# Rework of the kernel's tail: second layer norm's last half-row block interleaved with the deferred mLSTM state product

A Trainium2 kernel in Tile, reviewed for correctness before it was run.

## The reference

~~~python
import jax, jax.numpy as jnp
from jax import lax
import numpy as np
D_MODEL = 1024
BATCH = 1
SEQ = 512
DEPTH = 1
DEC_BATCH = 8
DEC_SEQ = 1
PAST_LEN = 4096
PAGE_SIZE = 128
N_META = 16
CHUNK = 128
ML_HEADS = 4
ML_DK = D_MODEL // ML_HEADS
ML_DV = D_MODEL // ML_HEADS
RT_HEADS = 4
RT_DK = D_MODEL // RT_HEADS
RT_DV = D_MODEL // RT_HEADS
ML_W = ML_HEADS * ML_DV
RT_W = RT_HEADS * RT_DV
D_FF = ((-(-8 * D_MODEL // 3) + 255) // 256) * 256
ROPE_BASE = 10000.0
ALPHA = (2 * DEPTH) ** 0.25
BETA = (8 * DEPTH) ** -0.25
LN_EPS = 1e-5
SPLIT_SIZES = (ML_HEADS * ML_DK, ML_HEADS * ML_DK, ML_W, ML_W, ML_HEADS, ML_HEADS,
               RT_HEADS * RT_DK, RT_HEADS * RT_DK, RT_W, RT_W, D_MODEL, D_MODEL)
D_IN = sum(SPLIT_SIZES)
kernel_name = "mlstm_retention_gated_hybrid_step"
def _starts():
    return [int(s) for s in np.cumsum((0,) + SPLIT_SIZES)]
def layer_norm(x, g, b):
    xf = x.astype(jnp.float32)
    mu = jnp.mean(xf, axis=-1, keepdims=True)
    var = jnp.mean(jnp.square(xf - mu), axis=-1, keepdims=True)
    return ((xf - mu) * lax.rsqrt(var + LN_EPS) * g.astype(jnp.float32) + b.astype(jnp.float32)).astype(x.dtype)
def to_heads(t, n_heads):
    b_, l_, _ = t.shape
    return t.reshape(b_, l_, n_heads, -1).transpose(0, 2, 1, 3)
def head_norm_merge(h, g):
    n_heads, d = h.shape[1], h.shape[3]
    mu = jnp.mean(h, axis=-1, keepdims=True)
    var = jnp.mean(jnp.square(h - mu), axis=-1, keepdims=True)
    h = (h - mu) * lax.rsqrt(var + LN_EPS) * g.astype(jnp.float32).reshape(n_heads, 1, d)
    b_, _, l_, _ = h.shape
    return h.transpose(0, 2, 1, 3).reshape(b_, l_, n_heads * d)
def rotary(t, pos):
    d = t.shape[-1]
    inv = ROPE_BASE ** (-jnp.arange(0, d, 2, dtype=jnp.float32) / d)
    ang = pos[:, None] * inv[None, :]
    cos, sin = jnp.cos(ang), jnp.sin(ang)
    t1, t2 = t[..., : d // 2], t[..., d // 2:]
    return jnp.concatenate([t1 * cos - t2 * sin, t1 * sin + t2 * cos], axis=-1)
def mlstm_step(carry, xs):
    C, n, m = carry
    q, k, v, logi, logf = xs
    L = q.shape[2]
    b = jnp.cumsum(logf, axis=-1)
    causal = jnp.tril(jnp.ones((L, L), dtype=bool))
    dmat = jnp.where(causal, b[..., :, None] - b[..., None, :] + logi[..., None, :], -jnp.inf)
    inter = b + m[..., None]
    m_t = jnp.maximum(inter, jnp.max(dmat, axis=-1))
    w_intra = jnp.exp(dmat - m_t[..., None])
    w_inter = jnp.exp(inter - m_t)
    s = jnp.einsum('bhtd,bhsd->bhts', q, k) * w_intra
    num = (w_inter[..., None] * jnp.einsum('bhtd,bhde->bhte', q, C)
           + jnp.einsum('bhts,bhse->bhte', s, v))
    den = w_inter * jnp.einsum('bhtd,bhd->bht', q, n) + jnp.sum(s, axis=-1)
    h = num / jnp.maximum(jnp.abs(den), jnp.exp(-m_t))[..., None]
    b_last = b[..., -1]
    g_s = b_last[..., None] - b + logi
    m_new = jnp.maximum(b_last + m, jnp.max(g_s, axis=-1))
    w_s = jnp.exp(g_s - m_new[..., None])
    w_c = jnp.exp(b_last + m - m_new)
    C_new = w_c[..., None, None] * C + jnp.einsum('bhs,bhsd,bhse->bhde', w_s, k, v)
    n_new = w_c[..., None] * n + jnp.einsum('bhs,bhsd->bhd', w_s, k)
    return (C_new, n_new, m_new), h
def retention_step(S, xs):
    q, k, v = xs
    L = q.shape[2]
    lg = jnp.log1p(-jnp.exp2(-5.0 - jnp.arange(RT_HEADS, dtype=jnp.float32)))
    t = jnp.arange(L, dtype=jnp.float32)
    causal = t[:, None] >= t[None, :]
    decay = jnp.where(causal[None], jnp.exp((t[:, None] - t[None, :])[None] * lg[:, None, None]), 0.0)
    scores = jnp.einsum('bhtd,bhsd->bhts', q, k) * decay[None]
    o = (jnp.einsum('bhts,bhse->bhte', scores, v)
         + jnp.exp((t + 1.0)[None, :] * lg[:, None])[None, :, :, None] * jnp.einsum('bhtd,bhde->bhte', q, S))
    w = jnp.exp((L - 1.0 - t)[None, :] * lg[:, None])
    S_new = jnp.exp(L * lg)[None, :, None, None] * S + jnp.einsum('hs,bhsd,bhse->bhde', w, k, v)
    return S_new, o
def run_prompt(step, carry, xs):
    lead = jax.tree_util.tree_map(lambda a: a[:, :, :N_META], xs)
    carry, h_lead = step(carry, lead)
    def to_chunks(a):
        b_, h_, l_ = a.shape[:3]
        a = a[:, :, N_META:].reshape(b_, h_, (l_ - N_META) // CHUNK, CHUNK, *a.shape[3:])
        return jnp.moveaxis(a, 2, 0)
    carry, h_rest = lax.scan(step, carry, jax.tree_util.tree_map(to_chunks, xs))
    h_rest = jnp.moveaxis(h_rest, 0, 2)
    h_rest = h_rest.reshape(h_rest.shape[0], h_rest.shape[1], -1, h_rest.shape[-1])
    return carry, jnp.concatenate([h_lead, h_rest], axis=2)
def run_single(step, carry, xs):
    return step(carry, xs)
def token_mix(x, pos, run, ml_state, rt_state, w_in, b_in, ml_norm_g, rt_norm_g, w_out):
    f32 = jnp.float32
    proj = x @ w_in + b_in
    st = _starts()
    (mq, mk, mv, mo, mi, mf, rq, rk, rv, rg, ga, gb) = jnp.split(proj, st[1:-1], axis=-1)
    q = to_heads(mq, ML_HEADS).astype(f32)
    k = to_heads(mk, ML_HEADS).astype(f32) * (ML_DK ** -0.5)
    v = to_heads(mv, ML_HEADS).astype(f32)
    logi = mi.astype(f32).transpose(0, 2, 1)
    logf = jax.nn.log_sigmoid(mf.astype(f32)).transpose(0, 2, 1)
    ml_state, h_a = run(mlstm_step, ml_state, (q, k, v, logi, logf))
    h_a = head_norm_merge(h_a, ml_norm_g) * jax.nn.sigmoid(mo.astype(f32))
    rq_h = rotary(to_heads(rq, RT_HEADS).astype(f32), pos)
    rk_h = rotary(to_heads(rk, RT_HEADS).astype(f32), pos) * (RT_DK ** -0.5)
    rv_h = to_heads(rv, RT_HEADS).astype(f32)
    rt_state, h_b = run(retention_step, rt_state, (rq_h, rk_h, rv_h))
    h_b = head_norm_merge(h_b, rt_norm_g) * jax.nn.silu(rg.astype(f32))
    merged = jax.nn.sigmoid(ga.astype(f32)) * h_a + jax.nn.sigmoid(gb.astype(f32)) * h_b
    return merged.astype(x.dtype) @ w_out, ml_state, rt_state
def swiglu(x, w_gate, w_up, w_down):
    return (jax.nn.silu(x @ w_gate) * (x @ w_up)) @ w_down
def trunk(x, pos, run, ml_states, rt_states, w_in, b_in, ml_norm_g, rt_norm_g, w_out,
          ln1_g, ln1_b, w_gate, w_up, w_down, ln2_g, ln2_b):
    out_ml, out_rt = [], []
    for l in range(DEPTH):
        mix, ml_s, rt_s = token_mix(x, pos, run, ml_states[l], rt_states[l], w_in[l], b_in[l],
                                    ml_norm_g[l], rt_norm_g[l], w_out[l])
        x = layer_norm(ALPHA * x + mix, ln1_g[l], ln1_b[l])
        x = layer_norm(ALPHA * x + swiglu(x, w_gate[l], w_up[l], w_down[l]), ln2_g[l], ln2_b[l])
        out_ml.append(ml_s)
        out_rt.append(rt_s)
    C = jnp.stack([s[0] for s in out_ml])
    n = jnp.stack([s[1] for s in out_ml])
    m = jnp.stack([s[2] for s in out_ml])
    S = jnp.stack(out_rt)
    return x, C, n, m, S
def setup_inputs(seed: int = 0) -> dict:
    key = jax.random.key(seed)
    ks = jax.random.split(key, 24)
    f32 = jnp.float32
    st = _starts()
    col_scale = jnp.ones((D_IN,), f32)
    col_scale = col_scale.at[st[2]:st[3]].set(BETA).at[st[8]:st[9]].set(BETA)
    w_in = jax.random.normal(ks[0], (DEPTH, D_MODEL, D_IN), f32) * (D_MODEL ** -0.5) * col_scale
    b_in = jax.random.normal(ks[1], (DEPTH, D_IN), f32) * 0.02
    f_bias = jnp.linspace(3.0, 6.0, ML_HEADS, dtype=f32) + 0.1 * jax.random.normal(ks[2], (DEPTH, ML_HEADS), f32)
    b_in = b_in.at[:, st[5]:st[6]].set(f_bias)
    return {
        "x_prompt": jax.random.normal(ks[3], (BATCH, SEQ, D_MODEL), f32),
        "x_sample": jax.random.normal(ks[4], (DEC_BATCH, DEC_SEQ, D_MODEL), f32),
        "state_mlstm_C": jax.random.normal(ks[5], (DEPTH, DEC_BATCH, ML_HEADS, ML_DK, ML_DV), f32) * 0.1,
        "state_mlstm_n": jax.random.normal(ks[6], (DEPTH, DEC_BATCH, ML_HEADS, ML_DK), f32) * 0.1,
        "state_mlstm_m": jax.random.normal(ks[7], (DEPTH, DEC_BATCH, ML_HEADS), f32),
        "state_ret_S": jax.random.normal(ks[8], (DEPTH, DEC_BATCH, RT_HEADS, RT_DK, RT_DV), f32) * 0.1,
        "meta_tokens": jax.random.normal(ks[9], (N_META, D_MODEL), f32),
        "w_in": w_in,
        "b_in": b_in,
        "ml_norm_g": 1.0 + 0.02 * jax.random.normal(ks[10], (DEPTH, ML_W), f32),
        "rt_norm_g": 1.0 + 0.02 * jax.random.normal(ks[11], (DEPTH, RT_W), f32),
        "w_out": jax.random.normal(ks[12], (DEPTH, D_MODEL, D_MODEL), f32) * (D_MODEL ** -0.5) * BETA,
        "ln1_g": 1.0 + 0.02 * jax.random.normal(ks[13], (DEPTH, D_MODEL), f32),
        "ln1_b": 0.02 * jax.random.normal(ks[14], (DEPTH, D_MODEL), f32),
        "w_gate": jax.random.normal(ks[15], (DEPTH, D_MODEL, D_FF), f32) * (D_MODEL ** -0.5) * BETA,
        "w_up": jax.random.normal(ks[16], (DEPTH, D_MODEL, D_FF), f32) * (D_MODEL ** -0.5) * BETA,
        "w_down": jax.random.normal(ks[17], (DEPTH, D_FF, D_MODEL), f32) * (D_FF ** -0.5) * BETA,
        "ln2_g": 1.0 + 0.02 * jax.random.normal(ks[18], (DEPTH, D_MODEL), f32),
        "ln2_b": 0.02 * jax.random.normal(ks[19], (DEPTH, D_MODEL), f32),
    }
def reference(x_prompt, x_sample, state_mlstm_C, state_mlstm_n, state_mlstm_m, state_ret_S,
              meta_tokens, w_in, b_in, ml_norm_g, rt_norm_g, w_out,
              ln1_g, ln1_b, w_gate, w_up, w_down, ln2_g, ln2_b):
    f32 = jnp.float32
    meta = jnp.broadcast_to(meta_tokens.astype(x_prompt.dtype)[None], (BATCH, N_META, D_MODEL))
    xp = jnp.concatenate([meta, x_prompt], axis=1)
    pos_p = jnp.arange(N_META + SEQ, dtype=f32)
    ml0 = [(jnp.zeros((BATCH, ML_HEADS, ML_DK, ML_DV), f32), jnp.zeros((BATCH, ML_HEADS, ML_DK), f32),
            jnp.zeros((BATCH, ML_HEADS), f32)) for _ in range(DEPTH)]
    rt0 = [jnp.zeros((BATCH, RT_HEADS, RT_DK, RT_DV), f32) for _ in range(DEPTH)]
    yp, p_C, p_n, p_m, p_S = trunk(xp, pos_p, run_prompt, ml0, rt0, w_in, b_in, ml_norm_g, rt_norm_g, w_out,
                                   ln1_g, ln1_b, w_gate, w_up, w_down, ln2_g, ln2_b)
    y_prompt = yp[:, N_META:]
    pos_s = PAST_LEN + jnp.arange(DEC_SEQ, dtype=f32)
    mls = [(state_mlstm_C[l].astype(f32), state_mlstm_n[l].astype(f32), state_mlstm_m[l].astype(f32))
           for l in range(DEPTH)]
    rts = [state_ret_S[l].astype(f32) for l in range(DEPTH)]
    y_sample, s_C, s_n, s_m, s_S = trunk(x_sample, pos_s, run_single, mls, rts, w_in, b_in, ml_norm_g, rt_norm_g,
                                         w_out, ln1_g, ln1_b, w_gate, w_up, w_down, ln2_g, ln2_b)
    return (y_prompt, y_sample, p_C, p_n, p_m, p_S, s_C, s_n, s_m, s_S)
_first_inputs = setup_inputs
def setup_inputs(seed=0):
    import zlib
    import numpy as np
    out = dict(_first_inputs(seed))
    spreads = {}
    factors = {'ml_norm_g': 8.0,
     'rt_norm_g': 8.0,
     'ln1_g': 2.73,
     'ln1_b': 2.852,
     'ln2_g': 2.829,
     'ln2_b': 2.842}
    for name, (base, spread) in spreads.items():
        noise = np.random.default_rng([zlib.crc32(name.encode()), seed]).standard_normal(out[name].shape)
        drawn = base * np.exp(spread * noise) if base else spread * noise
        out[name] = __import__('jax').numpy.asarray(drawn.astype(out[name].dtype))
    for name, factor in factors.items():
        out[name] = (out[name] * factor).astype(out[name].dtype)
    return out
_narrow_inputs = setup_inputs
def setup_inputs(seed=0):
    out = dict(_narrow_inputs(seed))
    wider = {'ml_norm_g': 5.39, 'rt_norm_g': 4.79, 'ln2_g': 3.23, 'ln2_b': 3.18}
    for name, times in wider.items():
        mean = out[name].mean()
        out[name] = (mean + times * (out[name] - mean)).astype(out[name].dtype)
    return out
_drawn_inputs = setup_inputs
def setup_inputs(seed=0):
    import zlib
    import numpy as np
    out = dict(_drawn_inputs(seed))
    spreads = {}
    factors = {}
    for name, (base, spread) in spreads.items():
        noise = np.random.default_rng([zlib.crc32(name.encode()), seed]).standard_normal(out[name].shape)
        drawn = base * np.exp(spread * noise) if base else spread * noise
        out[name] = __import__('jax').numpy.asarray(drawn.astype(out[name].dtype))
    for name, factor in factors.items():
        out[name] = (out[name] * factor).astype(out[name].dtype)
    return out
~~~

## The kernel before

This version passed the check below.

Parts that the change does not touch are left out, as marked.

~~~python
from collections import defaultdict
from contextlib import ExitStack
import numpy as np
import concourse.bass as bass
import concourse.tile as tile
from concourse import mybir
F32 = mybir.dt.float32
F32R = mybir.dt.float32r
I32 = mybir.dt.int32
AF = mybir.ActivationFunctionType
ALU = mybir.AluOpType
AX = mybir.AxisListType
PSUM = bass.MemoryType.PSUM
DRAM = bass.MemoryType.DRAM
D = 1024
NM = 16
T = 528
NB = 8
NT = T + NB
NQ = NT - NM
H = 4
FF = 22
ALPHA = 2 ** 0.25
EPS = 1e-5
STILE = []
# ... lines 26 to 31 left out
SW = _off
MID = 256
MIDC = (slice(256, 512), slice(656, 912))
DT = MID + NM
SEC = {"mq": 0, "mk": 1, "mv": 2, "mo": 3, "rq": 4, "rk": 5, "rv": 6, "rg": 7, "ga": 8, "gb": 9}
STREAM = [("mv", 0), ("mv", 1), ("mk", 0), ("mk", 1), ("mq", 0), ("mq", 1),
          ("rv", 0), ("rv", 1), ("rk", 0), ("rk", 1), ("rq", 0), ("rq", 1),
          ("mo", 0), ("ga", 0), ("mo", 1), ("ga", 1), ("rg", 0), ("rg", 1), ("gb", 0), ("gb", 1)]
NS = len(STREAM)
WIDE = ("mk", "mv", "rk", "rv")
C_BIN = 0
C_GML = C_BIN + H * NS
C_GRT = C_GML + 8
C_LN = C_GRT + 8
C_RW = C_LN + 32
C_BG = C_RW + 20
C_RS = C_BG + 1
C_N = C_RS + 8
WARM = 7
# ... lines 51 to 59 left out
def body(nc, tc, a, o):
    ctx = ExitStack()
    V = nc.vector
    G = nc.gpsimd
    A = nc.scalar
    PE = nc.tensor
    SP = nc.sync
    const = ctx.enter_context(tc.tile_pool(name="const", bufs=1))
    wp = ctx.enter_context(tc.tile_pool(name="w", bufs=3))
    dram = ctx.enter_context(tc.tile_pool(name="dram", bufs=1, space=DRAM))
    pmain = ctx.enter_context(tc.tile_pool(name="pmain", bufs=2, space=PSUM))
    paux = ctx.enter_context(tc.tile_pool(name="paux", bufs=2, space=PSUM))
# ... lines 72 to 76 left out
    def stt(out, x, s, y, op0, op1, **kw):
        V.scalar_tensor_tensor(out, x, s, y, op0=op0, op1=op1, **kw)
    def ts(out, x, s1, op0, s2=None, op1=None):
        if op1 is None:
            V.tensor_scalar(out, x, s1, None, op0=op0)
# ... lines 82 to 102 left out
    def aux():
        return paux.tile([128, 512], F32, name="aux")
    def acc():
        return paux.tile([128, 512], F32, name="acc")
    cols = const.tile([128, C_N], F32, name="cols")
    ident = const.tile([128, 128], F32, name="ident")
    ones = const.tile([128, 128], F32, name="ones")
    onesR = const.tile([128, 2], F32R, name="onesR")
    nhalf = const.tile([128, 8], F32, name="nhalf")
    G.memset(nhalf, -0.5)
    onesD = const.tile([128, 128], F32, name="onesD")
# ... lines 114 to 117 left out
    NU = a["wall"].shape[0]
    state = {"loaded": 0, "split": 0}
    def load_units(upto):
        while state["loaded"] < min(upto, NU):
            u = state["loaded"]
            raw[u] = wp.tile([128, 1024], F32, name="raw")
            SP.dma_start(raw[u], a["wall"][u])
            state["loaded"] += 1
    def split_units(upto):
        while state["split"] < min(upto, NU):
# ... lines 128 to 130 left out
            else:
                h = wp.tile([128, 1024], F32R, name="wH")
                l = wp.tile([128, 1024], F32R, name="wL")
            start(split_g(h, l, raw.pop(u)))
            wH[u], wL[u] = h, l
            state["split"] += 1
    def mm3(out, lh, ll, rh, rl, start, stop):
        PE.matmul(out, ll, rh, start=start, stop=False)
        PE.matmul(out, lh, rl, start=False, stop=False)
# ... lines 140 to 149 left out
    def run_step(st, side=None):
        if st.first:
            tick()
            flush()
            drv["ps"] = pmain.tile([128, 2, 512], F32, name="pp")
# ... lines 155 to 174 left out
    def run_pair(ks, rhs, lo, n, evac, side=None):
        tick()
        flush()
        ps = pmain.tile([128, 2, 512], F32, name="pp")
# ... lines 179 to 191 left out
    def root(pool, v, shape):
        r = pool.tile(shape, F32, name="nr")
# ... lines 194 to 196 left out
    mgd = dram.tile([128, 2, 4, NQ], F32, name="mgd")
    right = tc.alloc_tile_pool(name="mg", bufs=1, side="right")
    mgH = right.tile([128, 4, NQ], F32R, name="mgH")
    mgL = right.tile([128, 4, NQ], F32R, name="mgL")
    keep = tc.alloc_tile_pool(name="keep", bufs=1, side="right")
    sm = tc.alloc_tile_pool(name="sm", bufs=2, side="right")
    pa = ExitStack()
    wk = pa.enter_context(tc.tile_pool(name="wk", bufs=1))
    xp = pa.enter_context(tc.tile_pool(name="x", bufs=1))
    rows_p = tc.alloc_tile_pool(name="rows", bufs=1, side="right")
    xH = xp.tile([128, 8, NT], F32R, name="xH")
    xL = xp.tile([128, 8, NT], F32R, name="xL")
    def wt(name, shape, bufs, dt=F32):
        return (keep if name in ("tmp", "sg") else wk).tile(shape, dt, name=name, bufs=bufs)
    cs = wk.tile([128, 2, NT], F32, name="cs")
    gc = wk.tile([128, 3, 5, H], F32, name="gc")
    dsc = keep.tile([128, 3, H, NB], F32, name="dsc")
    nst = keep.tile([128, H, 2, NB], F32, name="nst")
    pnout = keep.tile([128, H, 2], F32, name="pnout")
    kH = wk.tile([128, 2, T], F32R, name="kH")
    kL = wk.tile([128, 2, T], F32R, name="kL")
    qH = wk.tile([128, 2, 512], F32R, name="qH")
    qL = wk.tile([128, 2, 512], F32R, name="qL")
    vH = wk.tile([128, 4, 258], F32R, name="vH")
    vL = wk.tile([128, 4, 258], F32R, name="vL")
    sH = wk.tile([128, SW], F32R, name="sH")
    sL = wk.tile([128, SW], F32R, name="sL")
    sw = wk.tile([128, SW], F32, name="sw")
    natr = keep.tile([128, 4, 256], F32, name="natr")
    ST = ((0, 16), (32, 48), (64, 80))
    vst = wk.tile([80, 4, 258], F32R, name="vst")
    kst = wk.tile([80, 256], F32R, name="kst")
    tri = wk.tile([80, 4, 128], F32R, name="tri")
# ... lines 230 to 238 left out
    wg = rows_p.tile([128, 8, 8], F32, name="wg")
    wgs = rows_p.tile([128, 8, 72], F32R, name="wgs")
    G.memset(wgs.bitcast(F32), 0.0)
    min_ = rows_p.tile([4, NB], F32, name="min")
    xs = [wt("raw2", [128, 2, NT], 4) for _ in range(4)]
    for u in range(2):
        raw[u] = wp.tile([128, 1024], F32, name="raw")
        wH[u] = wp.tile([128, 1024], F32R, name="wH")
        wL[u] = wp.tile([128, 1024], F32R, name="wL")
    state["loaded"] = state["split"] = 2
    warm = const.tile([128, 4], F32, name="warm")
# ... lines 250 to 268 left out
    first_ps = [pmain.tile([128, 2, 512], F32, name="pp") for _ in range(2)]
    gps = [aux(), aux()]
    GT = [(j, min(128, NT - 128 * j)) for j in range(5)]
# ... lines 272 to 296 left out
    gd = dram.tile([H, T], F32, name="gd")
    dd = dram.tile([1, 3 * H * NB], F32, name="dd")
    gs = {}
    def gate_in():
        li = rows_p.tile([8, NT], F32, name="li")
# ... lines 302 to 313 left out
        f = rows_p.tile([128, 5, 4], F32, name="gf")
# ... lines 315 to 318 left out
    def gate_logs():
        f = gs["f"]
        u, z, z2, p = (rows_p.tile([128, 5, 4], F32, name=n) for n in ("gu", "gz", "gz2", "gp"))
# ... lines 322 to 333 left out
    def gate_tr():
        f = gs["f"]
        lf = rows_p.tile([4, NT], F32, name="lf")
# ... lines 337 to 346 left out
    def gate_rows():
        li, f = gs["li"][0:4], gs["lf"]
        B, av, g, m, on, ws = (rows_p.tile([4, T], F32, name=n) for n in ("B", "av", "g", "m", "on", "ws"))
# ... lines 350 to 356 left out
        ngt = rows_p.tile([4, 1], F32, name="ngt")
# ... lines 358 to 361 left out
    def gate_rows2():
# ... lines 363 to 365 left out
        G.dma_start(o["pm"], m[:, T - 1:T])
        act(en, m, AF.Exp, scale=-1.0)
        ts(en, en, 1e18, ALU.min)
        tt(en, en, en, ALU.mult)
        ts(en, en, EPS, ALU.mult)
        yield
        yield
        dr = rows_p.tile([4, 3, NB], F32, name="dr")
        mm = rows_p.tile([4, NB], F32, name="mm")
        mn = rows_p.tile([4, NB], F32, name="mn")
        tt(mm, f[:, T:], min_, ALU.add)
        tt(mn, mm, li[:, T:], ALU.max)
        G.dma_start(o["dm"], mn)
        tt(dr[:, 0], mm, mn, ALU.subtract)
        tt(dr[:, 1], li[:, T:], mn, ALU.subtract)
        ts(dr[:, 2], mn, -1.0, ALU.mult)
        act(dr, dr, AF.Exp)
        yield
        ts(dr[:, 1], dr[:, 1], 1.0 / 16, ALU.mult)
        ts(dr[:, 2], dr[:, 2], 1e18, ALU.min)
        tt(dr[:, 2], dr[:, 2], dr[:, 2], ALU.mult)
        ts(dr[:, 2], dr[:, 2], EPS, ALU.mult)
        G.dma_start(dd.rearrange("o (s h b) -> (o h) s b", s=3, h=H), dr)
        G.dma_start(dsc.rearrange("p s h b -> p (s h b)"), dd.to_broadcast([128, 3 * H * NB]))
    def gate_cols(which):
        ps = aux()
        for s in which:
            src = gs[("av", "ws", "en")[s]]
            for j in range(4 if s == 2 else 5):
                lo, n = (NM + 128 * j, 128) if s == 2 else (128 * j, STILE[j][0])
                c = (s * 5 + j) * 4
                PE.transpose(ps[:n, c:c + 4], src[:, lo:lo + n], ident[:4, :4])
        pv = ps[:, 0:60].rearrange("p (s j h) -> p s j h", s=3, j=5)
        for s in which:
# ... lines 400 to 404 left out
    def lt(name, shape, bufs, dt=F32):
        if "p" not in late:
            rows_p.release()
            late["p"] = tc.alloc_tile_pool(name="late", bufs=1, side="right")
        return late["p"].tile(shape, dt, name=name, bufs=bufs)
    def nat(br):
        if br == "r":
            return natr
        if "nat" not in late:
            late["nat"] = lt("natm", [128, 4, 256], 1)
        return late["nat"]
# ... lines 416 to 421 left out
    def ev_raw(h, b, sec, dt):
        br = sec[0]
        wide = sec in WIDE
        def go(ps):
# ... lines 426 to 432 left out
            act(r[:, dt, lo:].rearrange("p (a b) -> p a b", a=2), ps[:, :, :w], AF.Identity, bias=bcol(h, b))
            if dt == 1 and sec not in ("rk", "rq"):
                dcols(h, sec, r)
            if sec == "mk":
# ... lines 437 to 440 left out
    def dcols(h, sec, r):
        d = tiles[h]
        br = sec[0]
        if sec[1] == "v":
            d["dc" + br] = sm.tile([128, 3, 2, NB], F32, name="dc")
        V.tensor_copy(d["dc" + br][:, "qkv".index(sec[1])], r[:, :, T:])
    def rotary(h, sec, part):
# ... lines 448 to 454 left out
        if part < 4:
            i = part - 2
            w = wt("tmp", [128, NT], 3)
            tt(w[:, lo:], r[:, 1, lo:], (s, c)[i], ALU.mult)
            tt(x[:, i, lo:], x[:, i, lo:], w[:, lo:], (ALU.subtract, ALU.add)[i])
            return
        i = part - 4
# ... lines 462 to 467 left out
    def ev_gate(h, b, sec, dt):
        def go(ps):
# ... lines 470 to 478 left out
            elif sec == "rg":
                t = wt("sg", [128, NQ], 4)
                stt(t.rearrange("p (a b) -> p a b", a=2), ps[:, :, :260], bcol(h, b),
                    sg.rearrange("p (a b) -> p a b", a=2), ALU.add, ALU.mult)
                d["sB", dt] = t
            else:
                tt(d["sB", dt], d["sB", dt], sg, ALU.mult)
        return go
    def transposed(src, js):
        ps = aux()
        for i, j in enumerate(js):
            m = STILE[j][0]
            for dt in range(2):
                PE.transpose(ps[:m, i * 256 + dt * 128:i * 256 + dt * 128 + 128],
                             src[:, dt, 128 * j:128 * j + m], ident)
        return ps
    def v_tr(h, br, js):
# ... lines 496 to 499 left out
        if js == (4,):
            act(vst[0:16, 3, 0:256], ps[:16, :256])
            yield
            tt(vst[64:80, 3, 0:256], ps[:16, :256], vst[0:16, 3, 0:256].bitcast(F32), ALU.subtract)
            G.dma_start(vst[32:48, :, 0:256], vst[0:16, :, 0:256])
            return
        c = slice(js[0], js[0] + n)
        act(vH[:m, c, 0:256], x)
        yield
        tt(vL[:m, c, 0:256], x, vH[:m, c, 0:256].bitcast(F32), ALU.subtract)
        lo = max(js[0], 1)
        for (p, q), src in ((ST[0], vH), (ST[2], vL)):
            G.dma_start(vst[p:q, lo - 1:c.stop - 1, 0:256], src[0:16, lo:c.stop, 0:256])
    def k_tr(h, br, js):
# ... lines 514 to 521 left out
        if js == (4,):
            for p, q in (ST[0], ST[2]):
                act(kst[p:q], ps[:16, :256], AF.Copy, scale=w(4))
            yield
            stt(kst[32:48], ps[:16, :256], w(4), kst[0:16].bitcast(F32), ALU.mult, ALU.subtract)
            return
        kwH = wt("kwH", [128, 2, 256], 2, F32R)
        kwL = wt("kwL", [128, 2, 256], 2, F32R)
        d["kwt", js[0]] = (kwH, kwL)
        for i, j in enumerate(js):
            d["kw", j] = (kwH[:, i], kwL[:, i])
            act(kwH[:m, i], ps[:m, i * 256:(i + 1) * 256], AF.Copy, scale=w(j))
        yield
        for i, j in enumerate(js):
            stt(kwL[:m, i], ps[:m, i * 256:(i + 1) * 256], w(j), kwH[:m, i].bitcast(F32), ALU.mult, ALU.subtract)
    def kv_mm(h, br, js):
        d = tiles[h]
        mid = br == "r" and js[0] == 2
        if js[0] == 0 or mid:
            d["acc"] = [acc(), acc()]
        for j in js:
            for dt in range(2):
                c = slice(dt * 128, (dt + 1) * 128)
                out = d["acc"][dt][:, :258]
                if j == 4:
                    PE.matmul(out, kst[:, c], vst[:, 3, :], start=False, stop=True)
                else:
                    kwH, kwL = d["kw", j]
                    mm3(out, kwH[:, c], kwL[:, c], vH[:, j, :], vL[:, j, :], j == 0 or mid and j == 2, br == "r" and j == 1)
    def kv_mid(h):
        for dt in range(2):
            act(sH[:, MIDC[dt]], tiles[h]["acc"][dt][:, :256])
        yield
        for dt in range(2):
            c = MIDC[dt]
            tt(sL[:, c], tiles[h]["acc"][dt][:, :256], sH[:, c].bitcast(F32), ALU.subtract)
    LATE = 1
    kvd = dram.tile([128, 4, 4, 258], F32, name="kvd")
    kve = dram.tile([80, 2, 258], F32, name="kve")
    def kv_save(h, br, js):
        if js == (4,):
            G.dma_start(kve[:, 0, :256], kst.bitcast(F32))
            G.dma_start(kve[:, 1], vst[:, 3, :].bitcast(F32))
            return
        c = slice(js[0], js[0] + 2)
        for i in range(2):
            G.dma_start(kvd[:, i, c, :256], tiles[h]["kwt", js[0]][i].bitcast(F32))
        for i, x in ((2, vH), (3, vL)):
            G.dma_start(kvd[:, i, c], x[:, c].bitcast(F32))
    def kv_load(pool):
        m = pool.tile([128, 4, 4, 258], F32R, name="kvm")
        e = pool.tile([80, 2, 258], F32R, name="kve")
        for i in range(4):
            n = 256 if i < 2 else 258
            SP.dma_start(m[:, i, :, :n].bitcast(F32), kvd[:, i, :, :n])
        SP.dma_start(e[:, 0, :256].bitcast(F32), kve[:, 0, :256])
        SP.dma_start(e[:, 1].bitcast(F32), kve[:, 1])
        return m, e
    def kv_late(m, e, ps, dt):
        c = slice(dt * 128, (dt + 1) * 128)
        for j in range(4):
            mm3(ps[:, dt, :258], m[:, 0, j, c], m[:, 1, j, c], m[:, 2, j, :], m[:, 3, j, :], j == 0, False)
        PE.matmul(ps[:, dt, :258], e[:, 0, c], e[:, 1, :], start=False, stop=True)
    def kv_out(h, br):
        d = tiles[h]
        out = o["pC"] if br == "m" else o["pS"]
        for dt in range(2):
            t = wt("tmp", [128, NT], 3)[:, :256]
            ps = d["acc"][dt]
            if br == "r":
                tt(t, ps[:, 0:256], sH[:, MIDC[dt]].bitcast(F32), ALU.add)
                tt(t, t, sL[:, MIDC[dt]].bitcast(F32), ALU.add, G)
            else:
                act(t, ps[:, 0:256])
                act(pnout[:, h, dt:dt + 1], ps[:, 256:257])
            G.dma_start(out[h, dt * 128:(dt + 1) * 128, :], t)
    def gload(h):
        d = tiles[h]
        d["G"] = wt("GD", [128, 2 * DT], 1)[:, :512]
        SP.dma_start(d["G"], gd[h:h + 1, NM:].to_broadcast([128, 512]))
    def dload(h):
        d = tiles[h]
        d["D"] = wt("GD", [128, 2 * DT], 1)
        SP.dma_start(d["D"], a["dtab"][h])
    def w_make(h, j):
        m, oc, off = STILE[j]
        n = 512 - oc
        act(sw[:m, off:off + n], tiles[h]["G"][:m, oc:], AF.Exp, bias=gc[:m, 0, j, h:h + 1], scale=-1.0)
        w = sw[:m, off:off + (112 if j == 0 else m)]
        G.affine_select(out=w, in_=w, pattern=[[1, 112 if j == 0 else m]], compare_op=ALU.is_ge, fill=0.0,
                        base=NM if j == 0 else 0, channel_multiplier=-1)
    def scores(h, br, j):
# ... lines 614 to 616 left out
        for dt in range(2):
            c = slice(128 * j, 128 * j + m)
            mm3(ps[:m, :n], kH[:, dt, c], kL[:, dt, c], qH[:, dt, oc:oc + n], qL[:, dt, oc:oc + n], dt == 0, dt == 1)
        x = sw[:m, off:off + n]
        if br == "m":
# ... lines 622 to 637 left out
        if j:
            tt(tri[32:48, j - 1, 112:], x[0:16, 0:16], tri[0:16, j - 1, 112:].bitcast(F32), ALU.subtract)
        if j < 4:
            tt(sL[:, off:off + n], x, sH[:, off:off + n].bitcast(F32), ALU.subtract)
    def pv(h, br, i):
        d = tiles[h]
        if i == 0:
            d["sum"] = sm.tile([128, 4], F32, name="sum")
            d["den"] = sm.tile([128, 4], F32, name="den")
        ps = acc()
        n = 258 if br == "m" else 256
        mid = br == "r" and i > 1
        if mid:
            for dt in range(2):
                c = slice(128 * i, 128 * i + 128)
                mm3(ps[:, :n], qH[:, dt, c], qL[:, dt, c], sH[:, MIDC[dt]], sL[:, MIDC[dt]], dt == 0, False)
        for j in range(2 if mid else 0, i + 1):
            m, oc, off = STILE[j]
            c = slice(off + 128 * i - oc, off + 128 * i - oc + 128)
            mm3(ps[:, :n], sH[:, c], sL[:, c], vH[:, j, :n], vL[:, j, :n], j == 0, False)
        PE.matmul(ps[:, :n], tri[:, i, :], vst[:, i, :n], start=False, stop=True)
        c = C_RS + 2 * h + i - 2
        act(nat(br)[:, i, :], ps[:, :256], accum_out=d["sum"][:, i:i + 1],
            **({"scale": cols[:, c:c + 1]} if mid else {}))
        if br == "m":
            V.tensor_copy(d["den"][:, i:i + 1], ps[:, 256:257])
    def head_norm(h, br):
        d = tiles[h]
        x = nat(br)
        mean, sq, e = d["sum"], sm.tile([128, 4], F32, name="sq"), d["den"]
# ... lines 668 to 672 left out
        for i in range(4):
            w = wt("tmp", [128, NT], 3)[:, :256]
            act(w, x[:, i, :], AF.Square, bias=mean[:, i:i + 1], accum_out=sq[:, i:i + 1])
        if br == "m":
            tt(e, e, gc[:, 2, 0:4, h], ALU.max)
        yield
        if br == "m":
            stt(sq, sq, 1.0 / 256, e, ALU.mult, ALU.add)
        else:
            ts(sq, sq, 1.0 / 256, ALU.mult, EPS, ALU.add)
        r = root(sm, sq, [128, 4])
        tt(mean, mean, r, ALU.mult, G)
        yield
        yield
        for i in range(4):
            ts(x[:, i, :], x[:, i, :], r[:, i:i + 1], ALU.mult, mean[:, i:i + 1], ALU.add)
        d["nat" + br] = x
    def back(h, br, et):
        ps = aux()
        for i in range(4):
            PE.transpose(ps[:, 128 * i:128 * (i + 1)], tiles[h]["nat" + br][:, i, et * 128:(et + 1) * 128], ident)
        return ps
    def gcol(h, br, et):
        c = (C_GML if br == "m" else C_GRT) + 2 * h + et
        return cols[:, c:c + 1]
    def dec_rows(h, br):
        d = tiles[h]
        dc = d["dc" + br]
        ps = aux()
        PE.transpose(ps[:32, :128], dc[:, 0:2].rearrange("p s t b -> p (s t b)"), ident)
        t = wt("tmp", [128, NT], 3)[:32, :128]
        act(t, ps[:32, :128])
        kq = dram.tile([32, 128], F32, name="kq%d%s" % (h, br))
        d["kq" + br] = kq
        G.dma_start(kq, t)
        vs = sm.tile([128, 2, NB], F32, name="vs")
# ... lines 709 to 713 left out
        d["y" + br] = sm.tile([128, 2, NB], F32, name="y")
    def dec_load(h, br, b):
        d = tiles[h]
        c = lt("dC", [128, 512], 3)
        SP.dma_start(c, a["sC" if br == "m" else "sS"][h, :, b, :])
        k = lt("dkq", [128, 512], 3)
        row = d["kq" + br].rearrange("(s b) c -> b s c", b=NB)[b:b + 1]
        SP.dma_start(k.rearrange("p (s c) -> p s c", s=4), row.broadcast_to([128, 4, 128]))
        d["dC" + br, b] = (c, k)
    def dec_unit(h, br, b):
# ... lines 724 to 726 left out
        for et in range(2):
            act(t[:, et, :], k[:, 256:512], AF.Copy, scale=d["vs" + br][:, et, b:b + 1])
        yield
        w = dsc[:, 0, h, b:b + 1] if br == "m" else float(GAMMA[h])
# ... lines 731 to 735 left out
    def dec_stat1(h, br):
        d = tiles[h]
        y = d["y" + br]
        pk = sm.tile([128, 2, NB], F32, name="pk")
        tt(pk[:, 0], y[:, 0], y[:, 1], ALU.add)
        if br == "m":
            dc = d["dcm"]
            n1 = sm.tile([128, 2, NB], F32, name="n1")
# ... lines 744 to 751 left out
    def dec_stat2(h, br):
# ... lines 753 to 755 left out
        ps = aux()
        PE.matmul(ps[:, :w], ones, pk.rearrange("p a b -> p (a b)")[:, :w], start=True, stop=True)
        yc = sm.tile([128, 2, NB], F32, name="yc")
        for et in range(2):
            stt(yc[:, et], ps[:, 0:NB], -1.0 / 256, y[:, et], ALU.mult, ALU.add)
        d["yc" + br] = yc
        y2 = sm.tile([128, 2, NB], F32, name="y2")
# ... lines 763 to 765 left out
        if br == "m":
            dn = sm.tile([128, NB], F32, name="dn")
            act(dn, ps[:, NB:2 * NB])
            da = sm.tile([128, NB], F32, name="da")
# ... lines 770 to 775 left out
    def dec_stat3(h, br):
        d = tiles[h]
        ps = aux()
        PE.matmul(ps[:, :NB], ones, d["y2" + br][:, 0], start=True, stop=True)
        v8 = sm.tile([128, NB], F32, name="v8")
        if br == "m":
            stt(v8, ps[:, :NB], 1.0 / 256, d["da"], ALU.mult, ALU.add)
        else:
            ts(v8, ps[:, :NB], 1.0 / 256, ALU.mult, EPS, ALU.add)
        r = root(sm, v8, [128, NB])
        yield
        hd = sm.tile([128, 2, NB], F32, name="hd")
# ... lines 788 to 796 left out
    def gated_b(h, dt, t):
        d = tiles[h]
        ps = back(h, "r", dt)
        sg = d["sB", dt]
        stt(t[:, :512], ps, gcol(h, "r", dt), sg[:, :512], ALU.mult, ALU.mult)
        if h < H - 1:
# ... lines 803 to 841 left out
    JP = ((0, 1), (2, 3), (4,))
    VT = {"m": (9, 11, 13), "r": (37, 39, 41)}
    KT = {"m": (18, 20, 22), "r": (46, 48, 50)}
    DEC = {"m": (33, 35, 37, 42, 47, 52, 56, 59), "r": (64, 67, 70, 73, 76, 79, 82, 85),
           "last": (58, 60, 62, 64, 66, 68, 70, 72)}
    KVS = (21, 23, 25)
    KV = {"m": (21, 23, 25), "r": (50, 54, 56)}
    SC = {"m": 28, "r": 56}
    DROW = {"m": 27, "r": 54}
    ROT = {"rk": (37, 38, 41, 42, 43, 44), "rq": (45, 46, 49, 50, 51, 52)}
    for h in range(H):
        for br in "mr":
            P = lambda f, *x, h=h, br=br: (lambda: f(h, br, *x))
# ... lines 855 to 912 left out
    def mg_load(c):
        if "mg" not in late:
            late["p"].release()
            late["mg"] = tc.alloc_tile_pool(name="mg0", bufs=1, side="right")
            late["mgx"] = late["mg"].tile([128, 2, 4, NQ], F32R, name="mg0")
# ... lines 918 to 951 left out
    zp = pb.enter_context(tc.tile_pool(name="z", bufs=1))
    bt = pb.enter_context(tc.tile_pool(name="bt", bufs=1))
    z = zp.tile([128, 8, NQ], F32, name="z")
    x1_pool = tc.alloc_tile_pool(name="x1", bufs=1)
    x1H = x1_pool.tile([128, 8, NQ], F32R, name="x1H")
    x1L = x1_pool.tile([128, 8, NQ], F32R, name="x1L")
    wz = tc.alloc_tile_pool(name="wz", bufs=1)
    wx = tc.alloc_tile_pool(name="wx", bufs=1)
    U2 = unit
    UF = unit + 8
    for i in (U2 + 3, UF + 3):
        extra[i] = lambda: (wz.tile([128, 1024], F32R, name="wzH"), wz.tile([128, 1024], F32R, name="wzL"))
    for i in range(4, 8):
        extra[U2 + i] = lambda: (wx.tile([128, 1024], F32R, name="wxH", bufs=4),
                                 wx.tile([128, 1024], F32R, name="wxL", bufs=4))
    Ssum = zp.tile([128, NQ], F32, name="Ssum")
# ... lines 968 to 972 left out
    def centre(mean, js, s, sq):
        for j in js:
            tt(z[:, j, s], z[:, j, s], mean, ALU.subtract)
            sq[j] = bt.tile([128, 260], F32, name="sq", bufs=8)
            act(sq[j], z[:, j, s], AF.Square)
    def fold(sq, js, eng=None):
        for j in js[1:]:
            tt(sq[js[0]], sq[js[0]], sq[j], ALU.add, eng)
    def token_cols(src, pc, start=True, stop=True):
        for i in range(5):
            PE.matmul(pc[:52, i:i + 1], src[:, i * 52:(i + 1) * 52], ones[:, 0:1], start=start, stop=stop)
    def over_tokens(r):
        pr = aux()
        for i in range(5):
            PE.transpose(pr[:, i * 52:(i + 1) * 52], r[:, i:i + 1].to_broadcast([52, 128]), ident[:52, :52])
        return pr
    def layer_norm(lo, finish):
        n = 260
        s = slice(lo, lo + n)
        ps = aux()
        PE.matmul(ps[:, :n], onesD, Ssum[:, s], start=True, stop=True)
        mean = ps[:, :n]
        yield
        sq = {}
        centre(mean, range(0, 4), s, sq)
        fold(sq, (0, 1, 2, 3), G)
        yield
        centre(mean, range(4, 8), s, sq)
        yield
        fold(sq, (4, 5, 6, 7, 0))
        yield
        pc = aux()
        token_cols(sq[4], pc)
        vc = bt.tile([52, 5], F32, name="vc", bufs=1)
        ts(vc, pc[:52, 0:5], 1.0 / D, ALU.mult, EPS, ALU.add)
        r = root(bt, vc, [52, 5])
        yield
        yield from finish(over_tokens(r)[:, :n], s)
    def gain(which, j):
        c = C_LN + which * 16 + j
        return cols[:, c:c + 1], cols[:, c + 8:c + 9]
    def ln1_finish(pr, s):
        for j in range(10):
            if j < 8:
                g, b = gain(0, j)
                stt(z[:, j, s], z[:, j, s], g, pr, ALU.mult, ALU.mult)
                act(z[:, j, s], z[:, j, s], AF.Identity, bias=b)
                act(x1H[:, j, s], z[:, j, s])
            if j >= 2:
                i = j - 2
                tt(x1L[:, i, s], z[:, i, s], x1H[:, i, s].bitcast(F32), ALU.subtract, G if i % 2 else V)
            if j == 4:
                yield
    def ln2_finish(pr, s):
        for j in range(3):
            g, b = gain(1, j)
            stt(z[:, j, s], z[:, j, s], g, pr, ALU.mult, ALU.mult)
            act(z[:, j, s], z[:, j, s], AF.Identity, bias=b)
            SP.dma_start(o["yT"][:, j, s], z[:, j, s])
        rb = bt.tile([128, 260], F32, name="rb", bufs=1)
        act(rb, pr)
        yield
        for j in range(3, 8):
            tt(z[:, j, s], z[:, j, s], rb, ALU.mult, G)
        yield
        for j in range(3, 8):
            g, b = gain(1, j)
            act(z[:, j, s], z[:, j, s], AF.Identity, bias=b, scale=g)
            SP.dma_start(o["yT"][:, j, s], z[:, j, s])
    def steps(gen, when):
        cnt = [0]
# ... lines 1044 to 1059 left out
    def units_at(first, when):
        when = list(when)
        cnt = [0]
        def go(i):
            for n, t in enumerate(when):
                if t == cnt[0]:
                    split_units(first + n + 1)
# ... lines 1067 to 1074 left out
    def load_z(j):
        SP.dma_start(z[:, j, :], a["xT"][:, j, NM:])
    load_z(0)
    load_z(1)
# ... lines 1079 to 1081 left out
    for u in range(4):
        run_pair(out_ks(u), rhs_mg, 0, 260, ev2(u, 0), each(wside, side_at((H * NS + u) * 4)))
    assert not sched
    side = each(units_at(UF, (5, 7, 9, 11)), steps(layer_norm(0, ln1_finish), (2, 3, 5, 7, 9, 11, 13)))
    for u in range(4):
# ... lines 1087 to 1092 left out
    hp = tc.alloc_tile_pool(name="h", bufs=1, side="right")
    hH = hp.tile([128, FF, NQ], F32R, name="hH")
    hL = hp.tile([128, FF, NQ], F32R, name="hL")
    full = [(0, 260), (260, 260)]
    NP = 4
# ... lines 1098 to 1107 left out
    def ev_g(i):
        def go(ps):
            g = bt.tile([128, NQ], F32, name="gt", bufs=2)
# ... lines 1111 to 1122 left out
    def ev_gu(i, lo):
        def go(ps):
            g = bt.tile([128, NQ], F32, name="gt", bufs=2)[:, :260]
# ... lines 1126 to 1140 left out
    for i in range(NP, FF):
        run_step(Step(unit, kcols, rhs_x1, full, True, True, ev_g(i)))
        run_step(Step(unit + 1, kcols, rhs_x1, full, True, True, ev_u(i)))
        unit += 2
    wz.release()
# ... lines 1146 to 1152 left out
    wy = tc.alloc_tile_pool(name="wy", bufs=3)
    UL = NU - 6
    for i in range(3):
        extra[UL + i] = lambda: (wy.tile([128, 1024], F32R, name="wyH"), wy.tile([128, 1024], F32R, name="wyL"))
    kvp = tc.alloc_tile_pool(name="kvp", bufs=1)
    kvx = kv_load(kvp)
    for j in range(6):
        k0 = 0
# ... lines 1161 to 1165 left out
    ks = [(k, tuple((UL + 2 * (k // 8) + i, slice(k % 8 * 128, k % 8 * 128 + 128)) for i in range(2))) for k in range(FF)]
    sA, sB = slice(0, 260), slice(260, NQ)
    def ev_pair(ps):
        stt(z[:, 6:8, sA], z[:, 6:8, sA], ALPHA, ps[:, :, :260], ALU.mult, ALU.add)
# ... lines 1170 to 1175 left out
    def ev_six(ps):
        stt(z[:, 6, sB], z[:, 6, sB], ALPHA, ps[:, 0, :260], ALU.mult, ALU.add)
        add_sum(6, sB)
    tail = {}
    ones7 = bt.tile([128, 128], F32, name="ones7")
    V.memset(ones7, 1.0 / 896)
    def seven():
        ps = aux()
        PE.matmul(ps[:, :260], ones7, Ssum[:, sB], start=True, stop=True)
        mean = ps[:, :260]
        yield
        sq = {}
        stt(z[:, 7, sB], z[:, 7, sB], ALPHA, mean, ALU.mult, ALU.subtract)
        centre(mean, range(0, 4), sB, sq)
        fold(sq, (0, 1, 2, 3), G)
        yield
        centre(mean, range(4, 7), sB, sq)
        yield
        fold(sq, (4, 5, 6, 0))
        tail["sq"] = sq
    lnA = layer_norm(0, ln2_finish)
    side = each(steps(lnA, (3, 4, 5, 7, 12, 15, 17)), steps(seven(), (13, 14, 15, 18)))
    run_pair([(k, ws[:1]) for k, ws in ks], rhs_h, 260, 260, ev_six, side)
    last_ps = {}
    run_pair([(k, ws[1:]) for k, ws in ks], rhs_h, 260, 260, lambda ps: last_ps.update(ps=ps), side)
    tick()
    flush()
    z7 = z[:, 7, sB]
    tt(z7, z7, last_ps["ps"][:, 0, :260], ALU.add)
    sq = tail["sq"]
    sq7 = bt.tile([128, 260], F32, name="sq", bufs=8)
    act(sq7, z7, AF.Square)
    pc = aux()
    token_cols(z7, pc)
    pd = aux()
    PE.matmul(pd[:, :260], onesD, z7, start=True, stop=True)
    tt(sq[4], sq[4], sq7, ALU.add)
    dc = bt.tile([52, 5], F32, name="dc", bufs=1)
    act(dc, pc[:52, 0:5], AF.Square, scale=1.0 / D)
    ts(dc, dc, -EPS, ALU.add)
    pv2 = acc()
    token_cols(sq[4], pv2)
    vc = bt.tile([52, 5], F32, name="vc", bufs=1)
    stt(vc, pv2[:52, 0:5], 1.0 / D, dc, ALU.mult, ALU.subtract)
    r = root(bt, vc, [52, 5])
    late_ps = pmain.tile([128, 2, 512], F32, name="pp")
    kv_late(*kvx, late_ps, 0)
    pr = over_tokens(r)
    kv_late(*kvx, late_ps, 1)
    for j in (6, 7, 0, 1, 2, 3, 4, 5):
        tt(z[:, j, sB], z[:, j, sB], pd[:, :260], ALU.subtract)
    for _ in lnA:
        pass
    t = bt.tile([128, NQ], F32, name="gt", bufs=2)[:, :512].rearrange("p (a b) -> p a b", a=2)
    tn = bt.tile([128, 2], F32, name="tn", bufs=1)
    def late_out(dt):
        act(t[:, dt], late_ps[:, dt, :256])
        act(tn[:, dt:dt + 1], late_ps[:, dt, 256:257])
        SP.dma_start(o["pC"][LATE][dt * 128:(dt + 1) * 128, :], t[:, dt])
    late_out(0)
    rb = bt.tile([128, 260], F32, name="rb", bufs=1)
    act(rb, pr[:, :260])
    for j in (6, 7):
        tt(z[:, j, sB], z[:, j, sB], rb, ALU.mult, G)
    def scale(j):
        tt(z[:, j, sB], z[:, j, sB], pr[:, :260], ALU.mult)
    def affine(j, vec):
        g, b = gain(1, j)
        if vec:
            ts(z[:, j, sB], z[:, j, sB], g, ALU.mult, b, ALU.add)
        else:
            act(z[:, j, sB], z[:, j, sB], AF.Identity, bias=b, scale=g)
    def put(j):
        SP.dma_start(o["yT"][:, j:j + 2, sB], z[:, j:j + 2, sB])
    for j in (0, 1, 2, 3, 4, 5):
        scale(j)
        if j in (0, 2, 4):
            affine(j, False)
        if j in (1, 3, 5):
            affine(j, True)
            put(j - 1)
    affine(6, False)
    affine(7, True)
    put(6)
    late_out(1)
    SP.dma_start(o["pn"][:, LATE], tn)
    kvp.release()
    wy.release()
    hp.release()
    pb.close()
    ctx.close()
def _gammas():
    lg = np.log1p(-np.exp2(-5.0 - np.arange(H, dtype=np.float32))).astype(np.float32)
    return lg
GAMMA = np.exp(_gammas()).astype(np.float32)
def _constants():
    lg = _gammas()
    inv = (10000.0 ** (-np.arange(0, 256, 2, dtype=np.float64) / 256)).astype(np.float32)
    pos = np.concatenate([np.arange(T), np.full(NB, 4096)]).astype(np.float32)
    ang = (pos[None, :] * inv[:, None]).astype(np.float32)
    cs = np.stack([np.cos(ang), np.sin(ang)], axis=1).astype(np.float32)
    u = np.arange(T, dtype=np.float32)[None, :] - np.arange(128, dtype=np.float32)[:, None]
    ch = np.where(u >= 0, np.exp((T - 1.0 - MID - np.arange(128))[None, :, None] * lg[:, None, None]), 0)
    dt = np.where(u >= 0, np.exp(np.maximum(u, 0)[None] * lg[:, None, None]), 0).astype(np.float32) / np.float32(16)
    w = np.exp(((T - 1.0) - np.arange(T))[None, :] * lg[:, None]).astype(np.float32) / np.float32(16)
    rw = np.zeros((128, H, 5), np.float32)
    for j in range(5):
        n = min(128, T - 128 * j)
        rw[:n, :, j] = w[:, 128 * j:128 * j + n].T
    dt = np.concatenate([dt[:, :, :DT], ch[:, :, :DT].astype(np.float32) / np.float32(16)], axis=2).astype(np.float32)
# ... lines 1286 to 1288 left out
def _pack(inp):
# ... lines 1290 to 1305 left out
    for h in range(H):
        for b, (sec, dt) in enumerate(STREAM):
            c = colsof(h, sec, dt)
            units.append(unit(wi[:, c]))
# ... lines 1310 to 1345 left out
OUTS = {
    "yT": (128, 8, NQ),
    "pC": (H, 256, 256),
    "pS": (H, 256, 256),
    "pn": (128, H, 2),
    "pm": (H, 1),
    "dC": (H, 128, NB, 512),
# ... lines 1353 to 1356 left out
def kernel(**inputs):
    import concourse.bacc as _bacc
    from concourse.bass_utils import run_bass_kernel_spmd as _run
    arr = _pack(inputs)
    nc = _bacc.Bacc("TRN2", target_bir_lowering=False, num_devices=1)
    a = {n: nc.dram_tensor(n, v.shape, mybir.dt.from_np(v.dtype), kind="ExternalInput").ap() for n, v in arr.items()}
    o = {n: nc.dram_tensor(n, s, F32, kind="ExternalOutput").ap() for n, s in OUTS.items()}
    with tile.TileContext(nc) as tc:
        body(nc, tc, a, o)
    r = _run(nc, [arr], core_ids=[0]).results[0]
    y = r["yT"].transpose(2, 1, 0).reshape(NQ, D)
    def unst(s):
        return np.ascontiguousarray(
            s.reshape(H, 128, NB, 2, 256).transpose(2, 0, 4, 3, 1).reshape(1, NB, H, 256, 256))
    pn = r["pn"].transpose(1, 2, 0).reshape(1, 1, H, 256)
    dn = r["dn"].transpose(3, 1, 2, 0).reshape(1, NB, H, 256)
    return (np.ascontiguousarray(y[:512])[None], np.ascontiguousarray(y[512:])[:, None],
            r["pC"][None, None], np.ascontiguousarray(pn), r["pm"].reshape(1, 1, H), r["pS"][None, None],
            unst(r["dC"]), np.ascontiguousarray(dn), np.ascontiguousarray(r["dm"].T)[None], unst(r["dS"]))
~~~

## The change

The change shortens the serial tail after the last down-projection. The squares of the last chunk are summed into the variance by a second accumulating matmul instead of a vector add. The deferred `kv_late` product is split by key tile and spread over separate PSUM tiles, so that the tensor engine has work while the reciprocal root is computed. The final scaling, affine and output steps become one loop over the eight feature chunks, which shares the affine work between the vector and scalar engines and slips the two `late_out` evacuations in between.

~~~diff
--- before.py
+++ after.py
@@ -576,13 +576,15 @@
             SP.dma_start(m[:, i, :, :n].bitcast(F32), kvd[:, i, :, :n])
         SP.dma_start(e[:, 0, :256].bitcast(F32), kve[:, 0, :256])
         SP.dma_start(e[:, 1].bitcast(F32), kve[:, 1])
         return m, e
-    def kv_late(m, e, ps, dt):
+    def kv_late(m, e, ps, dt, js):
         c = slice(dt * 128, (dt + 1) * 128)
-        for j in range(4):
-            mm3(ps[:, dt, :258], m[:, 0, j, c], m[:, 1, j, c], m[:, 2, j, :], m[:, 3, j, :], j == 0, False)
-        PE.matmul(ps[:, dt, :258], e[:, 0, c], e[:, 1, :], start=False, stop=True)
+        for j in js:
+            if j < 4:
+                mm3(ps[:, :258], m[:, 0, j, c], m[:, 1, j, c], m[:, 2, j, :], m[:, 3, j, :], j == 0, False)
+            else:
+                PE.matmul(ps[:, :258], e[:, 0, c], e[:, 1, :], start=False, stop=True)
     def kv_out(h, br):
         d = tiles[h]
         out = o["pC"] if br == "m" else o["pS"]
         for dt in range(2):
@@ -1201,65 +1203,55 @@
     tick()
     flush()
     z7 = z[:, 7, sB]
     tt(z7, z7, last_ps["ps"][:, 0, :260], ALU.add)
-    sq = tail["sq"]
+    sq4 = tail["sq"][4]
     sq7 = bt.tile([128, 260], F32, name="sq", bufs=8)
     act(sq7, z7, AF.Square)
+    pv2 = acc()
     pc = aux()
     token_cols(z7, pc)
+    for i in range(5):
+        for n, x in enumerate((sq4, sq7)):
+            PE.matmul(pv2[:52, i:i + 1], x[:, i * 52:(i + 1) * 52], ones[:, 0:1], start=(n == 0), stop=(n == 1))
     pd = aux()
     PE.matmul(pd[:, :260], onesD, z7, start=True, stop=True)
-    tt(sq[4], sq[4], sq7, ALU.add)
     dc = bt.tile([52, 5], F32, name="dc", bufs=1)
     act(dc, pc[:52, 0:5], AF.Square, scale=1.0 / D)
     ts(dc, dc, -EPS, ALU.add)
-    pv2 = acc()
-    token_cols(sq[4], pv2)
     vc = bt.tile([52, 5], F32, name="vc", bufs=1)
     stt(vc, pv2[:52, 0:5], 1.0 / D, dc, ALU.mult, ALU.subtract)
     r = root(bt, vc, [52, 5])
-    late_ps = pmain.tile([128, 2, 512], F32, name="pp")
-    kv_late(*kvx, late_ps, 0)
+    lps = [acc(), pmain.tile([128, 2, 512], F32, name="pp")[:, 0]]
+    kv_late(*kvx, lps[0], 0, (0, 1))
+    for j in range(8):
+        tt(z[:, j, sB], z[:, j, sB], pd[:, :260], ALU.subtract)
     pr = over_tokens(r)
-    kv_late(*kvx, late_ps, 1)
-    for j in (6, 7, 0, 1, 2, 3, 4, 5):
-        tt(z[:, j, sB], z[:, j, sB], pd[:, :260], ALU.subtract)
+    kv_late(*kvx, lps[0], 0, (2, 3, 4))
+    kv_late(*kvx, lps[1], 1, range(5))
     for _ in lnA:
         pass
     t = bt.tile([128, NQ], F32, name="gt", bufs=2)[:, :512].rearrange("p (a b) -> p a b", a=2)
     tn = bt.tile([128, 2], F32, name="tn", bufs=1)
     def late_out(dt):
-        act(t[:, dt], late_ps[:, dt, :256])
-        act(tn[:, dt:dt + 1], late_ps[:, dt, 256:257])
+        act(t[:, dt], lps[dt][:, :256])
+        act(tn[:, dt:dt + 1], lps[dt][:, 256:257])
         SP.dma_start(o["pC"][LATE][dt * 128:(dt + 1) * 128, :], t[:, dt])
-    late_out(0)
-    rb = bt.tile([128, 260], F32, name="rb", bufs=1)
-    act(rb, pr[:, :260])
-    for j in (6, 7):
-        tt(z[:, j, sB], z[:, j, sB], rb, ALU.mult, G)
-    def scale(j):
+    for j in range(8):
+        g, b = gain(1, j)
         tt(z[:, j, sB], z[:, j, sB], pr[:, :260], ALU.mult)
-    def affine(j, vec):
-        g, b = gain(1, j)
-        if vec:
-            ts(z[:, j, sB], z[:, j, sB], g, ALU.mult, b, ALU.add)
-        else:
+        if j in (3, 6):
+            gp, bp = gain(1, j - 1)
+            ts(z[:, j - 1, sB], z[:, j - 1, sB], gp, ALU.mult, bp, ALU.add)
+        if j not in (2, 5):
             act(z[:, j, sB], z[:, j, sB], AF.Identity, bias=b, scale=g)
-    def put(j):
-        SP.dma_start(o["yT"][:, j:j + 2, sB], z[:, j:j + 2, sB])
-    for j in (0, 1, 2, 3, 4, 5):
-        scale(j)
-        if j in (0, 2, 4):
-            affine(j, False)
-        if j in (1, 3, 5):
-            affine(j, True)
-            put(j - 1)
-    affine(6, False)
-    affine(7, True)
-    put(6)
-    late_out(1)
-    SP.dma_start(o["pn"][:, LATE], tn)
+        if j == 1:
+            late_out(0)
+        if j == 4:
+            late_out(1)
+            SP.dma_start(o["pn"][:, LATE], tn)
+        if j % 2:
+            SP.dma_start(o["yT"][:, j - 1:j + 1, sB], z[:, j - 1:j + 1, sB])
     kvp.release()
     wy.release()
     hp.release()
     pb.close()
~~~

## The check

The check is the build for the chip, then a run in the instruction-level simulator with its race detector on. The run must end, and the outputs must be finite and agree with the reference within bounds. The ways it can end:

A. it passes
B. a data race: two accesses to the same memory (SBUF, PSUM or DRAM) that nothing orders, a PSUM bank conflict among them
C. a semaphore race: a wait that different increments can meet, or an increment or clear that is not ordered with a wait and can change what the wait sees
D. deadlock or hang: instructions wait on each other for ever, whether the build finds the cycle, the simulator stops, or the run times out
E. NaN or inf turns up in an output or on the way
F. wrong values: finite, but they differ from the reference by more than the check allows
G. a read of memory that was never written or still holds another tile's data, or an access out of bounds
H. the build refuses the kernel: no space, an operand or instruction that the hardware rules do not allow, or a check of the builder such as low-precision accumulation
I. the chip stops the program with an error

## The review, before the run

**PSUM slots.** `pmain` holds two 2-bank tiles. `paux` holds two `aux` and two `acc` tiles, so all eight banks are allocated. The new tail takes two `acc` tiles, `pv2` and `lps[0]`, which fit their two slots. `lps[1]` takes a `pmain` slot as `late_ps` did; the older `pmain` tile was evacuated by `ev_six`. The `aux` order is `pc`, `pd`, `pr`. `pr` needs one slot back, and `pc` ends at `act(dc, pc[:52, 0:5], ...)`, which already precedes `r`. No cycle is visible.

**Accumulation in `pv2`.** For each column `i`, the `sq4` matmul has `start=True` and the `sq7` matmul follows at once with `stop=True`. The PSUM page of the Trainium skill says a starting matmul clears the written bits of the whole bank over the quadrants it writes. Column `i` is finished before column `i+1` starts, so only bits of closed groups are cleared. Same-bank accesses to one tile stay in program order, so ready `sq4` matmuls cannot overtake the `sq7` ones.

**`kv_late`.** `lps[0]` gets `j` = 0, 1 and then 2, 3, 4. `start` comes only at `j == 0`, and the stop is on the `e` matmul. The transposes of `over_tokens` between the halves write `pr`, another bank. `lps[1]` runs `range(5)`. The slices `ps[:, :258]` match the new 2-D operands.

**Variance.** `tail["sq"][4]` already folds chunks 0 to 6, and adding `sq7` by matmul gives the old sum. `dc` and `vc` are unchanged.

**Centring.** `tt(z[:, j, sB], ..., pd[:, :260], ALU.subtract)` comes after the `z7` matmuls and `sq7`, so those read the uncentred `z7`. All eight chunks are covered.

**`late_out`.** `t` and both columns of `tn` are written before their DMAs. `late_out(1)` at `j == 4` precedes the `pn` store.

**The final loop deserves the least trust.** Chunks 2 and 5 skip the scalar-engine affine (`if j not in (2, 5)`) and get it one trip later on the vector engine (`if j in (3, 6)`, on chunk `j - 1`). The store is under `if j % 2` and sends chunks `j - 1` and `j`.

| j | scaled | affine | stored |
|---|---|---|---|
| 0 | 0 | 0 | – |
| 1 | 1 | 1 | 0, 1 |
| 2 | 2 | – | – |
| 3 | 3 | 2, 3 | 2, 3 |
| 4 | 4 | 4 | – |
| 5 | 5 | – | 4, **5** |
| 6 | 6 | **5**, 6 | – |
| 7 | 7 | 7 | 6, 7 |

Chunk 2 is the even member of its pair, so its late affine lands before the store at `j == 3`. Chunk 5 is the odd member. Its store is issued at `j == 5`, and `ts(z[:, j - 1, sB], ..., gp, ..., bp, ...)` runs only at `j == 6`. Tile honours program order: the `ts` waits for the DMA's read. That is no race; the store deterministically sends the normalised value without gain or bias. Nothing stores chunk 5 again.

**Size of the error.** Features 640–767 of rows 260–519 are wrong, which includes all eight decode rows. `ln2_g` is about 2.83 with a spread near 0.18, and `ln2_b` has a spread near 0.18. A value near 2.83·x leaves as x, roughly 65 % off on one eighth of those columns. Over all of `y_sample` that is about 0.23 relative in rms, and over `y_prompt` about 0.16. Every value stays finite. The old code called `affine(5, True)` before `put(4)`.

**Reads of unwritten bytes.** All PSUM columns read, among them `pv2[:52, 0:5]`, `lps[dt][:, :257]` and `pr[:, :260]`, are written first. The vector and scalar operand forms in the tail already existed.

Chances: A 3 %, B 1 %, C 0.5 %, D 1.5 %, E 0.5 %, F 91 %, G 1 %, H 1 %, I 0.5 %.

Forecast: F

## The result

The version gave wrong values.

~~~text
output 0 (1, 512, 1024): relative error 1.601e-01 (under 2e-2 is asked for); farthest at (0, 467, 671): -3.6756629943847656 for -11.482860565185547
output 1 (8, 1, 1024): relative error 2.362e-01 (under 2e-2 is asked for); farthest at (6, 0, 723): -3.455542802810669 for -10.262472152709961
output 2 (1, 1, 4, 256, 256): relative error 2.103e-06 (under 2e-2 is asked for); farthest at (0, 0, 3, 134, 156): -0.01692621409893036 for -0.016927644610404968
output 3 (1, 1, 4, 256): relative error 2.043e-06 (under 2e-2 is asked for); farthest at (0, 0, 3, 172): -0.21925288438796997 for -0.21925175189971924
output 4 (1, 1, 4): relative error 4.103e-07 (under 2e-2 is asked for); farthest at (0, 0, 1): 1.98052978515625 for 1.9805281162261963
output 5 (1, 1, 4, 256, 256): relative error 4.757e-07 (under 2e-2 is asked for); farthest at (0, 0, 3, 25, 73): 0.4262455403804779 for 0.4262465536594391
output 6 (1, 8, 4, 256, 256): relative error 7.633e-07 (under 2e-2 is asked for); farthest at (0, 4, 1, 191, 171): 0.06265801191329956 for 0.06265629827976227
output 7 (1, 8, 4, 256): relative error 9.541e-07 (under 2e-2 is asked for); farthest at (0, 4, 1, 191): -0.049540139734745026 for -0.049541108310222626
output 8 (1, 8, 4): relative error 2.384e-07 (under 2e-2 is asked for); farthest at (0, 4, 0): 1.4083787202835083 for 1.4083791971206665
output 9 (1, 8, 4, 256, 256): relative error 2.286e-07 (under 2e-2 is asked for); farthest at (0, 2, 3, 62, 87): -0.34778863191604614 for -0.3477882742881775
~~~

## The repair

A later version passed the same check. Against the failing version:

~~~diff
--- before.py
+++ after.py
@@ -1233,22 +1233,22 @@
     t = bt.tile([128, NQ], F32, name="gt", bufs=2)[:, :512].rearrange("p (a b) -> p a b", a=2)
     tn = bt.tile([128, 2], F32, name="tn", bufs=1)
     def late_out(dt):
         act(t[:, dt], lps[dt][:, :256])
         act(tn[:, dt:dt + 1], lps[dt][:, 256:257])
         SP.dma_start(o["pC"][LATE][dt * 128:(dt + 1) * 128, :], t[:, dt])
     for j in range(8):
         g, b = gain(1, j)
         tt(z[:, j, sB], z[:, j, sB], pr[:, :260], ALU.mult)
-        if j in (3, 6):
+        if j in (3, 5):
             gp, bp = gain(1, j - 1)
             ts(z[:, j - 1, sB], z[:, j - 1, sB], gp, ALU.mult, bp, ALU.add)
-        if j not in (2, 5):
+        if j not in (2, 4):
             act(z[:, j, sB], z[:, j, sB], AF.Identity, bias=b, scale=g)
         if j == 1:
             late_out(0)
         if j == 4:
             late_out(1)
             SP.dma_start(o["pn"][:, LATE], tn)
         if j % 2:
             SP.dma_start(o["yT"][:, j - 1:j + 1, sB], z[:, j - 1:j + 1, sB])
     kvp.release()
~~~

## Why

**The fault.** The final loop over the eight feature chunks delays the affine of chunk 5 by one trip but keeps the store schedule. Three conditions together cause it:

- `if j not in (2, 5):` skips the scalar-engine affine of chunks 2 and 5 on their own trips.
- `if j in (3, 6):` applies it one trip later, through `ts(z[:, j - 1, sB], ..., gp, ALU.mult, bp, ALU.add)`.
- `if j % 2:` stores chunks `j - 1` and `j` together at the end of each odd trip.

Chunk 2 is the even member of its pair. At `j == 3` the `ts` on chunk 2 is written before the store of chunks 2 and 3, so that pair leaves complete.

Chunk 5 is the odd member of its pair. At `j == 5` it is multiplied by `pr`, gets no affine, and is stored with chunk 4. The `ts` on chunk 5 follows at `j == 6`. Tile orders that write after the DMA's read of the same bytes, so the stored values are always the ungained, unbiased ones. Chunk 5 of `sB` is not stored again.

**How the message follows.** Chunk 5 holds features 640 to 767, and `sB` is rows 260 to 519. Both farthest elements lie there: (467, 671) in the prompt, and decode row 6, feature 723. Their values, -3.68 for -11.48 and -3.46 for -10.26, are short by factors of 3.12 and 2.97. That fits a missing gain of about 2.83 and a missing bias.

The gain contributes 1.83/2.83 ≈ 0.647 of an affected value. In the prompt, 252 of 512 rows and one chunk of eight are affected: √(0.492/8) · 0.647 ≈ 0.160, against the reported 1.601e-01. All eight decode rows are affected: √(1/8) · 0.647 ≈ 0.229, against 2.362e-01. This takes the reported error as an rms ratio, whose formula is not printed; the agreement supports it.

**The repair.** It changes two tuples, and both are needed.

- `if j in (3, 5):` now runs the delayed `ts` on chunk 4 at `j == 5`, before that trip's store.
- `if j not in (2, 4):` gives chunk 5 its affine on its own trip, also before the store, and keeps chunk 4 from receiving it twice.

With the first change alone, chunk 4 would get the affine twice and chunk 5 none. With the second alone, chunk 4 would get none, and chunk 5 would get a second one after its store. Neither half was run. Together they cure the fault: every delayed chunk is now the even member of its pair. The division of labour stays at two vector affines and six scalar ones.

**Not involved.** The repair leaves untouched the `pv2` accumulation, the split `kv_late`, the centring loop, `late_out` and the PSUM allocation, and that version passes. Outputs 2 and 3, which include the deferred head, agree to about 2e-6 even in the failing run.

**Not settled.** No comparison chunk by chunk is printed, so it is the arithmetic and the repair that confine the error to chunk 5.

## On a chip

Yes. The same wrong features would leave a chip, with no error raised, because the store is ordered before the late affine and nothing stores that chunk again. This rests on the code; no chip run is shown.

## The review in hindsight

The forecast was right, and so was the cause. What decided it was the table with one row per trip for scaled, affine and stored. It put chunk 5 in the stored column at `j == 5` and in the affine column only at `j == 6`. Separating the even member of a pair from the odd one explained why the same delay is harmless for chunk 2.

The review also ruled out a race by noting that the later `ts` waits for the DMA's read, which led to wrong values rather than B. Its size estimates of 0.16 and 0.23 are close to the reported 0.1601 and 0.2362. The run shows no flaw in it.

## What to carry to other kernels

When per-chunk work is delayed by a trip and stores go out in pairs, write down for each chunk the trip of its last write and the trip of its store. The delay is safe only for the member of a pair whose store still lies ahead. Automatic ordering does not help here: it faithfully keeps a store before a later write, so the result is a stable wrong value and not a race. Estimating the size of the error from the share of elements touched and the error in each is a cheap way to test such a cause against the reported figure.
